# A change to a kernel

A Trainium2 kernel in Tile for eight cores. Each change is traced through the code before it is run; then its result is given, and at the end why.

## The inputs

From the reference program:

~~~python
D_MODEL = 1024
BATCH = 1
SEQ = 256
DEPTH = 1
DIFF_HEADS = D_MODEL // 256
DIFF_QK_DIM = 64
DIFF_V_DIM = 2 * DIFF_QK_DIM
DIFF_WIDTH = DIFF_HEADS * DIFF_V_DIM
MOBA_HEADS = D_MODEL // 128
MOBA_HEAD_DIM = 64
MOBA_WIDTH = MOBA_HEADS * MOBA_HEAD_DIM
MOBA_BLOCK = 256
MOBA_TOPK = 3
MIX_WIDTH = DIFF_WIDTH + MOBA_WIDTH
Q_BLOCK = 128
DIFF_QK_COLS = DIFF_HEADS * 2 * DIFF_QK_DIM
IN_COLS = 2 * DIFF_QK_COLS + DIFF_WIDTH + 3 * MOBA_WIDTH
REL_BUCKETS = 32
REL_MAX_DIST = 128
N_BIAS_COLS = 2 * DIFF_HEADS + MOBA_HEADS
PEER_HEADS = 8
PEER_NKEYS = 128
PEER_N_EXPERTS = PEER_NKEYS * PEER_NKEYS
PEER_KEY_DIM = 128
PEER_TOPK = 16
PEER_CHUNK = 128
NORM_EPS = 1e-6
NEG_INF = -1e30
kernel_name = 'hymba_diffattn_moba_peer_block'
_drawn_inputs = setup_float32
def setup_float32(seed: int = 0) -> dict:
    key = jax.random.key(0)
    ks = jax.random.split(key, 18)
    D = D_MODEL
    f32 = jnp.float32
    nrm = lambda k, shape, s: jax.random.normal(k, shape, f32) * s
    return {
        'x': nrm(ks[0], (BATCH, SEQ, D), 1.0),
        'c': nrm(ks[1], (BATCH, D), 1.0),
        'rel_bias': nrm(ks[2], (REL_BUCKETS, N_BIAS_COLS), 0.5),
        'w_ada': nrm(ks[3], (DEPTH, D, 6 * D), D ** -0.5),
        'b_ada': nrm(ks[4], (DEPTH, 6 * D), 0.02),
        'norm1_g': 1.0 + nrm(ks[5], (DEPTH, D), 0.05),
        'w_in': nrm(ks[6], (DEPTH, D, IN_COLS), D ** -0.5),
        'diff_lambda': nrm(ks[7], (DEPTH, 4, DIFF_QK_DIM), 0.1),
        'diff_subln_g': 1.0 + nrm(ks[8], (DEPTH, DIFF_V_DIM), 0.05),
        'w_out': nrm(ks[9], (DEPTH, MIX_WIDTH, D), MIX_WIDTH ** -0.5),
        'norm2_g': 1.0 + nrm(ks[10], (DEPTH, D), 0.05),
        'peer_wq': nrm(ks[11], (DEPTH, D, PEER_HEADS * 2 * PEER_KEY_DIM), D ** -0.5),
        'peer_keys': nrm(ks[12], (DEPTH, PEER_HEADS, 2, PEER_NKEYS, PEER_KEY_DIM), PEER_KEY_DIM ** -0.5),
        'peer_u': nrm(ks[13], (DEPTH, PEER_N_EXPERTS, D), D ** -0.5),
        'peer_v': nrm(ks[14], (DEPTH, PEER_N_EXPERTS, D), PEER_HEADS ** -0.5),
        'final_g': 1.0 + nrm(ks[15], (D,), 0.05),
    }
def setup_float32(seed=0):
    import zlib
    import numpy as np
    out = dict(_drawn_inputs(seed))
    spreads = {}
    factors = {}
    for name, (base, spread) in spreads.items():
        noise = np.random.default_rng([zlib.crc32(name.encode()), seed]).standard_normal(out[name].shape)
        drawn = base * np.exp(spread * noise) if base else spread * noise
        out[name] = __import__('jax').numpy.asarray(drawn.astype(out[name].dtype))
    for name, factor in factors.items():
        out[name] = (out[name] * factor).astype(out[name].dtype)
    return out
def setup_inputs():
    return {k: jnp.asarray(v).astype(jnp.bfloat16) for k, v in setup_float32(0).items()}
~~~

## The kernel

This version passes the check below.

~~~python
import math
import ml_dtypes
import numpy as np
import concourse.bass as bass
from concourse import mybir
BF = mybir.dt.bfloat16
F32 = mybir.dt.float32
I32 = mybir.dt.int32
U32 = mybir.dt.uint32
U16 = mybir.dt.uint16
ALU = mybir.AluOpType
ACT = mybir.ActivationFunctionType
AX = mybir.AxisListType
EPS = 1e-6
CORES = ("core_a", "core_b", "hbm")
def input_shard_spec():
    return {
        "c": (None, CORES),
        "w_ada": (None, CORES, None),
        "w_out": (None, None, CORES),
        "peer_wq": (None, None, CORES),
        "peer_keys": (None, CORES, None, None, None),
        "peer_u": (None, CORES, None),
        "peer_v": (None, CORES, None),
        "final_g": (CORES,),
    }
def _bucket(n):
    n = np.asarray(n)
    nf = np.maximum(n, 1).astype(np.float32)
    large = 16 + (np.log(nf / np.float32(16)) / np.float32(math.log(8.0)) * np.float32(16)).astype(np.int32)
    return np.where(n < 16, n, np.minimum(large, 31))
def _constants():
    blob = np.zeros((128, 640), np.float32)
    blob[:, :128] = np.eye(128)
    blob[:, 512:640] = np.eye(128)[::-1]
    for i in range(383):
        dist = 255 - i
        row = 32 if dist < 0 else int(_bucket(dist))
        blob[row, 128 + i] = 1.0
    flags = np.zeros((8, 18), np.float32)
    for r in range(8):
        g, par = r // 2, r % 2
        f = 1.0 - par
        flags[r, 0:4] = [1.0, f, 0.0, 1.0 - f]
        flags[r, 4:8] = [0.0, 0.0, f, f]
        flags[r, 8:10] = [f, 1.0 - f]
        flags[r, 10 + r] = 1.0
    bf = ml_dtypes.bfloat16
    return blob.astype(bf), flags
def kernel(tc, ins, outs):
    nc = tc.nc
    v, a, g, pe, sp = nc.vector, nc.scalar, nc.gpsimd, nc.tensor, nc.sync
    out = outs[0]
    blob_np, flags_np = _constants()
    blob_d = nc.inline_tensor(blob_np, name="k_blob")
    flags_d = nc.inline_tensor(flags_np, name="k_flags")
    def after(x, y):
        tc.add_manual_dep(
            x.ins, y.ins.name,
            mybir.DependencyInfo(mybir.DependencyClass.Sync, mybir.DependencyReason.DATA),
            reason="issue order of loads",
        )
    from contextlib import ExitStack
    with ExitStack() as st:
        P = st.enter_context(tc.sbuf_pool(name="sb", bufs=1))
        UP = st.enter_context(tc.sbuf_pool(name="up", bufs=4))
        PS = st.enter_context(tc.psum_pool(name="ps", bufs=1))
        DR = st.enter_context(tc.tile_pool(name="dr", bufs=1, space=bass.MemoryType.DRAM))
        shares = {"xt": "sA", "O10": "sA", "xn": "sB", "O20": "sB", "wqT": "sC", "O11": "sC",
                  "xT": "sD", "O21": "sD", "wada": "sE", "Ag": "sE", "hT": "sF", "WA0": "sF", "win": "sG", "WA1": "sG",
                  "dg": "sH", "ot0": "sH", "junk2": "sI", "ot1": "sI", "rb": "sJ", "rs2": "sJ",
                  "wq": "sK", "h2n": "sK", "wS1": "sK", "wk": "sM", "wS0": "sM",
                  "oc": "sN", "g2b": "sN", "pr": "sO", "yS0": "sO", "wo": "sP", "yS1": "sP", "spk0": "spk", "spk1": "spk", "sp20": "sp2", "sp21": "sp2"}
        def T(shape, dt, name):
            return P.tile(shape, dt, name=name, tag=shares.get(name, name))
        def mm_ps(shape=(128, 512), dt=F32):
            return PS.tile(list(shape), dt, tag="mm", bufs=4, name="mm")
        def tr_ps(shape=(128, 1024), dt=BF):
            return PS.tile(list(shape), dt, tag="tr", bufs=2, name="tr")
        E = mybir.EngineType
        st.enter_context(tc.manual_schedule(engines={E.PE, E.DVE, E.Activation, E.Pool, E.SP}))
        mp1 = T([128, 16], F32, "mp1"); mr1 = T([128, 8, 16], F32, "mr1")
        mp2 = T([128, 24], F32, "mp2"); mr2 = T([128, 8, 24], F32, "mr2")
        mp3 = T([128, 8], F32, "mp3"); mr3 = T([128, 8, 8], F32, "mr3")
        atT = T([128, 256], BF, "atT"); atA = T([128, 8, 256], BF, "atA")
        x1b = T([128, 256], BF, "x1b"); x1A = T([128, 8, 256], BF, "x1A")
        ssS = T([1, 256], F32, "ssS"); ssA = T([8, 256], F32, "ssA")
        eS = [T([48, 8, 16], BF, f"eS{t}") for t in range(2)]
        eR = [T([128, 3, 16], BF, f"eR{t}") for t in range(2)]
        wS = [None, None]
        wR = [T([128, 8, 16, 16], BF, f"wR{t}") for t in range(2)]
        yS = [None, None]
        yR = [T([128, 8, 128], BF, f"yR{t}") for t in range(2)]
        fS = [T([128, 66], I32, f"fS{t}") for t in range(2)]
        fR = [T([128, 8, 66], I32, f"fR{t}") for t in range(2)]
        shared = [mr1, mr2, mr3, atA, x1A, ssA, *eR, *wR, *yR, *fR]
        cc = st.enter_context(tc.collective(
            replica_groups=[list(range(8))], shared_outs=[s[:] for s in shared], sems=len(shared)))
        sem_of = {id(s): cc.sems[i] for i, s in enumerate(shared)}
        def xchg(dst, src, dst_ap=None, src_ap=None, **pat):
            s = sem_of[id(dst)]
            d = dst[:] if dst_ap is None else dst_ap
            inc = cc.remote_dma_broadcast_einops(d, src[:] if src_ap is None else src_ap, remote_sem=s, **pat)
            cc.wait_inc(s, inc, acquire=[dst[:]])
        AG = dict(repeat="R p f -> S p R f")
        blob = T([128, 640], BF, "blob")
        rows = T([64, 128], BF, "rows")
        relx = T([33, 16], BF, "relx")
        ccol = T([128, 1], BF, "ccol")
        xt = T([128, 2, 1024], BF, "xt")
        wada = T([128, 6144], BF, "wada")
        a.dma_start(out=ccol[:], in_=ins["c"].rearrange("o p -> p o"))
        a.dma_start(out=relx[0:32, :], in_=ins["rel_bias"][:, :])
        a.preload_act_table_set("natural_log_exp_and_others")
        for t in range(2):
            sp.dma_start(out=xt[:, t, :], in_=ins["x"][0, t * 128:(t + 1) * 128, :])
        sp.dma_start(out=blob[:], in_=blob_d[:, :])
        sp.dma_start(out=wada[:, 0:2048], in_=ins["w_ada"][0, :, 0:2048])
        g.memset(relx[32:33, :], -1e30)
        g.dma_start(out=rows[0:48, :], in_=ins["b_ada"][0].rearrange("(k c) -> k c", c=128))
        g.dma_start(out=rows[48:56, :], in_=ins["norm1_g"][0].rearrange("(k c) -> k c", c=128))
        g.dma_start(out=rows[56:64, :], in_=ins["norm2_g"][0].rearrange("(k c) -> k c", c=128))
        pid = sp.partition_id()
        win = T([128, 3, 8, 128], BF, "win")
        cb = pid * 64 + (pid % 2) * 1472
        wview = ins["w_in"][0].rearrange("(k p) c -> p k c", p=128)
        L = {}
        def load_win(j):
            L["win", j] = sp.dma_start(out=win[:, j, :, :], in_=wview[:, :, bass.ds(cb + j * 512, 128)])
        load_win(0)
        flg = T([128, 18], F32, "flg")
        sp.dma_start(out=flg[:], in_=flags_d[bass.ds(pid, 1), :].broadcast_to([128, 18]))
        lamt = T([128, 4, 64], BF, "lamt")
        g.dma_start(out=lamt[:], in_=ins["diff_lambda"].rearrange("o a b -> o (a b)").broadcast_to([128, 256]).rearrange("p (a b) -> p a b", a=4))
        subc = T([128, 1], BF, "subc")
        g.dma_start(out=subc[:], in_=ins["diff_subln_g"].rearrange("o p -> p o"))
        idn = blob[:, 0:128]
        oneh = blob[0:33, 128:512]
        flip = blob[:, 512:640]
        col = T([128, 2, 128], I32, "col")
        g.iota(col[:], [[0, 2], [1, 128]], base=0, channel_multiplier=0)
        iof = T([128, 128, 16], BF, "iof")
        g.iota(iof[:], [[1, 128], [0, 16]], base=0, channel_multiplier=0, allow_small_or_imprecise_dtypes=True)
        epsc = T([128, 1], F32, "epsc"); v.memset(epsc[:], EPS)
        onc = T([128, 128], BF, "onc"); v.memset(onc[:], 1.0)
        on8 = T([8, 128], F32, "on8"); v.memset(on8[:], 1.0)
        qz = T([128, 2, 256], BF, "qz"); v.memset(qz[:], 0.0)
        warm = T([128, 512], BF, "warm"); v.memset(warm[:], 0.0)
        lnh = T([128, 1], F32, "lnh"); v.memset(lnh[:], math.log(0.5))
        def keep_clock(n):
            for _ in range(n):
                pe.matmul(PS.tile([128, 512], F32, tag="y", bufs=2, name="y")[:], warm[:, 0:128], warm[:], start=True, stop=True)
        keep_clock(7)
        ec = T([128, 1], F32, "ec"); cs = T([128, 1], BF, "cs")
        ss1 = T([128, 2], F32, "ss1"); rs1 = T([128, 2], F32, "rs1")
        junk = T([128, 1024], BF, "junk")
        junk2 = T([128, 1024], BF, "junk2")
        a.activation(ec[:], ccol[:], ACT.Exp, bias=0.0, scale=-1.0)
        a.activation(junk[:], xt[:, 0, :], ACT.Square, accum_out=ss1[:, 0:1])
        v.tensor_scalar(ec[:], ec[:], 1.0, None, ALU.add)
        v.reciprocal(ec[:], ec[:])
        v.tensor_tensor(cs[:], ec[:], ccol[:], ALU.mult)
        v.scalar_tensor_tensor(junk2[:], xt[:, 1, :], 1.0, xt[:, 1, :], ALU.mult, ALU.mult, accum_out=ss1[:, 1:2])
        relp = T([33, 16], BF, "relp")
        rv = relp[:].rearrange("p (g q m) -> p g q m", g=4, q=2)
        v.tensor_copy(rv[:, :, 0, :], relx[:, 0:8].rearrange("p (m g) -> p g m", m=2))
        v.tensor_copy(rv[:, :, 1, :], relx[:, 8:16].rearrange("p (g m) -> p g m", g=4))
        def rstd(t, n, dst, ssum):
            a.activation(dst, ssum, ACT.Ln, bias=epsc[0:dst.shape[0], :], scale=1.0 / n)
            a.activation(dst, dst, ACT.Exp, bias=0.0, scale=-0.5)
        xn = T([128, 2, 1024], BF, "xn")
        pxt = []
        def norm_x(t):
            rstd(t, 1024, rs1[:, t:t + 1], ss1[:, t:t + 1])
            v.tensor_scalar(xn[:, t, :], xt[:, t, :], rs1[:, t:t + 1], None, ALU.mult)
        def transpose_x(t):
            pt = tr_ps()
            for k in range(8):
                pe.transpose(pt[:, k * 128:(k + 1) * 128], xn[:, t, k * 128:(k + 1) * 128], idn)
            pxt.append(pt)
        rc = T([128, 64], F32, "rc")
        m1 = T([16, 384], BF, "m1")
        xT = T([128, 8, 256], BF, "xT")
        norm_x(0)
        pb = mm_ps()
        pe.matmul(pb[0:16, 0:384], relp[:], oneh, start=True, stop=True)
        a.copy(m1[:], pb[0:16, 0:384])
        norm_x(1)
        keep_clock(1)
        transpose_x(0)
        pm = mm_ps()
        for j in range(16):
            pe.matmul(pm[:, j:j + 1], wada[:, j * 128:(j + 1) * 128], cs[:], start=True, stop=True)
        a.copy(xT[:, :, 0:128], pxt[0][:].rearrange("p (k c) -> p k c", k=8))
        send1 = v.tensor_copy(mp1[:], pm[:, 0:16])
        xchg(mr1, mp1, **AG)
        prow = mm_ps((128, 1024), BF)
        pe.transpose(prow[:, 0:64], rows[:], idn[0:64, 0:64])
        transpose_x(1)
        v.tensor_copy(rc[:], prow[:, 0:64])
        v.tensor_copy(xT[:, :, 128:256], pxt[1][:].rearrange("p (k c) -> p k c", k=8))
        scr = DR.tile([16 * 384], BF, name="scr")
        bt = T([128, 2, 256], BF, "bt")
        sp.dma_start(out=scr[:].rearrange("(m i) -> m i", m=16), in_=m1[:])
        load_win(1)
        after(L["win", 1], send1)
        wv2 = scr[bass.ds(pid * 768, 767)].unsqueeze(0)
        sp.dma_start(out=bt[:], in_=bass.AP(tensor=wv2.tensor, offset=wv2.offset, ap=[[1, 128], [384, 2], [1, 256]]))
        load_win(2)
        for c0, c1 in ((2048, 4096), (4096, 5120)):
            sp.dma_start(out=wada[:, c0:c1], in_=ins["w_ada"][0, :, c0:c1])
        uview = ins["peer_u"][0].rearrange("(k p) c -> p k c", p=128)
        Uc = []
        def load_u(j):
            u = UP.tile([128, 2, 1024], BF, name="uc")
            L["u", j] = sp.dma_start(out=u[:], in_=uview[:, 2 * j:2 * j + 2, :])
            Uc.append(u)
        load_u(0)
        xs = T([128, 2, 128], BF, "xs")
        sp.dma_start(out=xs[:], in_=ins["x"][0].rearrange("(t p) c -> p t c", p=128)[:, :, bass.ds(pid * 128, 128)])
        wq = T([128, 8, 256], BF, "wq")
        L["wq"] = sp.dma_start(out=wq[:], in_=ins["peer_wq"][0].rearrange("(k p) c -> p k c", p=128))
        keys = T([128, 2, 128], BF, "keys")
        sp.dma_start(out=keys[:], in_=ins["peer_keys"][0, 0].rearrange("s n d -> n s d"))
        wo = T([128, 8, 128], BF, "wo")
        sp.dma_start(out=wo[:], in_=ins["w_out"][0].rearrange("(k p) c -> p k c", p=128))
        fgb = T([128, 128], BF, "fgb")
        g.dma_start(out=fgb[:], in_=ins["final_g"][:].unsqueeze(0).broadcast_to([128, 128]))
        mod1 = T([128, 16], F32, "mod1")
        v.tensor_reduce(mod1[:], mr1[:].rearrange("p r j -> p j r"), AX.X, ALU.add)
        v.tensor_tensor(mod1[:], mod1[:], rc[:, 0:16], ALU.add)
        gs1 = T([128, 8], F32, "gs1")
        v.scalar_tensor_tensor(gs1[:], mod1[:, 8:16], 1.0, rc[:, 48:56], ALU.add, ALU.mult)
        hT = T([128, 8, 256], BF, "hT")
        kT = T([128, 256], BF, "kT"); vt = T([128, 2, 128], BF, "vt")
        for k in range(8):
            if k in (2, 5, 7):
                a.activation(hT[:, k, :], xT[:, k, :], ACT.Identity, bias=mod1[:, k:k + 1], scale=gs1[:, k:k + 1])
            else:
                v.tensor_scalar(hT[:, k, :], xT[:, k, :], gs1[:, k:k + 1], mod1[:, k:k + 1], ALU.mult, ALU.add)
        keep_clock(2)
        pqk = [mm_ps(), mm_ps()]
        for j in range(2):
            for k in range(8):
                pe.matmul(pqk[j][:, 0:256], win[:, j, k, :], hT[:, k, :], start=(k == 0), stop=(k == 7))
        lprod = T([128, 2, 64], F32, "lprod"); lsum = T([128, 2], F32, "lsum")
        lv = lamt[:].rearrange("p (u w) d -> p u w d", u=2)
        v.tensor_tensor(lprod[:], lv[:, :, 0, :], lv[:, :, 1, :], ALU.mult)
        v.tensor_reduce(lsum[:], lprod[:], AX.X, ALU.add)
        a.activation(lsum[:], lsum[:], ACT.Exp)
        nlam = T([128, 1], F32, "nlam")
        v.scalar_tensor_tensor(nlam[:], lsum[:, 1:2], -0.2, lsum[:, 0:1], ALU.add, ALU.subtract)
        alp = T([128, 2, 2], F32, "alp")
        av = alp[:].rearrange("p n m -> p (n m)")
        v.scalar_tensor_tensor(av, flg[:, 4:8], nlam[:], flg[:, 0:4], ALU.mult, ALU.add)
        gcol = T([128, 1], F32, "gcol")
        v.tensor_scalar(gcol[:], subc[:], 0.8, None, ALU.mult)
        v.tensor_scalar(gcol[:], gcol[:], flg[:, 8:9], flg[:, 9:10], ALU.mult, ALU.add)
        nf = T([128, 1], F32, "nf")
        v.tensor_scalar(nf[:], flg[:, 8:9], -0.5, None, ALU.mult)
        a.mul(qz[64:128, 1, :], pqk[0][64:128, 0:256], 0.125)
        a.mul(qz[0:64, 0, :], pqk[0][0:64, 0:256], 0.125)
        v.tensor_copy(kT[:], pqk[1][:, 0:256])
        pv = mm_ps()
        def v_proj(t):
            for k in range(8):
                pe.matmul(pv[:, t * 128:(t + 1) * 128], hT[:, k, t * 128:(t + 1) * 128], win[:, 2, k, :],
                          start=(k == 0), stop=(k == 7))
        nm = T([128, 2, 2], F32, "nm"); Z = T([128, 2, 2], F32, "Z")
        pr = T([128, 2, 2, 256], BF, "pr")
        def logits(qt, m, dst):
            W = 256 if qt else 128
            pe.matmul(dst, flip, bt[:, m, 256 - W:256], start=True, stop=False)
            pe.matmul(dst, qz[:, m, qt * 128:(qt + 1) * 128], kT[:, 0:W], start=False, stop=True)
        def exps(qt, m, src):
            a.activation(pr[:, qt, m, 0:src.shape[-1]], src, ACT.Exp, bias=nm[:, qt, m:m + 1], scale=1.0,
                         accum_out=Z[:, qt, m:m + 1])
        for m in range(2):
            lg = mm_ps()
            logits(1, m, lg[:, 0:256])
            v.tensor_reduce(nm[:, 1, m:m + 1], lg[:, 0:256], AX.X, ALU.max, negate=True)
            exps(1, m, lg[:, 0:256])
        lg = mm_ps()
        lv0 = lg[:, 0:256].rearrange("p (m k) -> p m k", m=2)
        for m in range(2):
            logits(0, m, lv0[:, m, :])
        v.tensor_reduce(nm[:, 0, :], lv0, AX.X, ALU.max, negate=True)
        for m in range(2):
            exps(0, m, lv0[:, m, :])
        v_proj(0)
        v_proj(1)
        v.tensor_copy(vt[:], pv[:, 0:256].rearrange("p (t c) -> p t c", t=2))
        kyT = T([128, 2, 128], BF, "kyT"); wqT = T([128, 2, 1024], BF, "wqT"); wk = T([128, 8, 256], BF, "wk")
        def wq_transpose(s, eng):
            pw = tr_ps()
            for k in range(8):
                pe.transpose(pw[:, k * 128:(k + 1) * 128], wq[:, k, s * 128:(s + 1) * 128], idn)
            (a.copy if eng is a else v.tensor_copy)(wqT[:, s, :], pw[:])
        def key_transpose():
            pky = mm_ps((128, 1024), BF)
            for s in range(2):
                pe.transpose(pky[:, s * 128:(s + 1) * 128], keys[:, s, :], idn)
            a.copy(kyT[:], pky[:, 0:256].rearrange("p (s n) -> p s n", s=2))
        def wk_fold(kk, eng):
            pw = PS.tile([128, 512], F32, tag="y", bufs=2, name="y")
            for k in range(2 * kk, 2 * kk + 2):
                for s in range(2):
                    o = (k - 2 * kk) * 256 + s * 128
                    pe.matmul(pw[:, o:o + 128], wqT[:, s, k * 128:(k + 1) * 128], kyT[:, s, :], start=True, stop=True)
            (a.copy if eng is a else v.tensor_copy)(wk[:, 2 * kk:2 * kk + 2, :].rearrange("p k c -> p (k c)"), pw[:])
        UT = T([128, 16, 8, 128], BF, "UT")
        def u_transpose(e, eng, in_y=False, bank=tr_ps):
            pu = PS.tile([128, 1024], BF, tag="y", bufs=2, name="yt") if in_y else bank((128, 1024), BF)
            for k in range(8):
                pe.transpose(pu[:, k * 128:(k + 1) * 128], Uc[e // 2][:, e % 2, k * 128:(k + 1) * 128], idn)
            dst = UT[:, e, :, :].rearrange("p k c -> p (k c)")
            if eng is None:
                return dst, pu
            (a.copy if eng is a else v.tensor_copy)(dst, pu[:])
        early = []
        rz = T([128, 2, 2], F32, "rz")
        cf = T([128, 2, 2, 2], F32, "cf")
        pT = T([128, 6, 128], BF, "pT")
        po = {}
        oc = T([128, 2, 2, 2, 64], F32, "oc")
        oa = T([128, 2, 128], F32, "oa")
        ocv = oc[:].rearrange("p t n m c -> p t n (m c)")
        so = T([128, 2], F32, "so")
        order = {1: [(0, 0), (0, 1), (1, 0), (1, 1)], 0: [(0, 0), (1, 0)]}
        pps = {}
        def p_transpose(qt):
            pp = tr_ps()
            for i, (n, kt) in enumerate(order[qt]):
                pe.transpose(pp[:, i * 128:(i + 1) * 128], pr[:, qt, n, kt * 128:(kt + 1) * 128], idn)
            o, w = (0, 4) if qt else (4, 2)
            (v.tensor_copy if qt else a.copy)(pT[:, o:o + w, :], pp[:, 0:w * 128].rearrange("p (i c) -> p i c", i=w))
        def coef(qt):
            v.reciprocal(rz[:, qt, :], Z[:, qt, :])
            v.tensor_tensor(cf[:, qt, :, :], rz[:, qt, :].unsqueeze(2).broadcast_to([128, 2, 2]), alp[:], ALU.mult)
        def p_v(qt):
            base = 0 if qt else 4
            po[qt] = mm_ps()
            pov = po[qt][:, 0:256].rearrange("p (n c) -> p n c", n=2)
            for n in range(2):
                its = [(base + i, kt) for i, (n_, kt) in enumerate(order[qt]) if n_ == n]
                for j, (i, kt) in enumerate(its):
                    pe.matmul(pov[:, n, :], pT[:, i, :], vt[:, kt, :], start=(j == 0), stop=(j == len(its) - 1))
        def mix_o(qt):
            v.tensor_tensor(oc[:, qt].rearrange("p n m c -> p (n m) c"),
                            po[qt][:, 0:256].rearrange("p (x c) -> p x c", c=64),
                            cf[:, qt].rearrange("p n m -> p (n m)").unsqueeze(2).broadcast_to([128, 4, 64]), ALU.mult)
            v.tensor_tensor(oa[:, qt, :], ocv[:, qt, 0, :], ocv[:, qt, 1, :], ALU.add)
            v.scalar_tensor_tensor(junk[:, qt * 128:(qt + 1) * 128], oa[:, qt, :], 1.0, oa[:, qt, :], ALU.mult, ALU.mult,
                                   accum_out=so[:, qt:qt + 1])
        p_transpose(1)
        p_transpose(0)
        coef(1)
        p_v(1)
        coef(0)
        mix_o(1)
        p_v(0)
        mix_o(0)
        pm2 = mm_ps()
        for j in range(24):
            pe.matmul(pm2[:, j:j + 1], wada[:, (16 + j) * 128:(17 + j) * 128], cs[:], start=True, stop=True)
        v.tensor_copy(mp2[:], pm2[:, 0:24])
        xchg(mr2, mp2, **AG)
        xsT = T([128, 256], F32, "xsT")
        pxs = mm_ps((128, 1024), BF)
        for e in range(2):
            early.append(u_transpose(e, None, e == 0, mm_ps))
        keep_clock(2)
        a.activation(so[:], so[:], ACT.Ln, bias=epsc[:], scale=1.0 / 128)
        a.activation(so[:], so[:], ACT.Exp, bias=0.0, scale=nf[:])
        on = T([128, 2, 128], BF, "on")
        pon = tr_ps()
        v.tensor_scalar(on[:, 0, :], oa[:, 0, :], so[:, 0:1], None, ALU.mult)
        a.activation(on[:, 1, :], oa[:, 1, :], ACT.Copy, bias=0.0, scale=so[:, 1:2])
        for t in range(2):
            pe.transpose(pon[:, t * 128:(t + 1) * 128], on[:, t, :], idn)
        for t in range(2):
            pe.transpose(pxs[:, t * 128:(t + 1) * 128], xs[:, t, :], idn)
        send2 = v.tensor_scalar(atT[:], pon[:, 0:256], gcol[:], None, ALU.mult)
        xchg(atA, atT, **AG)
        load_u(1)
        after(L["u", 1], send2)
        load_u(2)
        key_transpose()
        wq_transpose(0, a)
        wq_transpose(1, a)
        keep_clock(2)
        mod2 = T([128, 24], F32, "mod2")
        v.tensor_reduce(mod2[:], mr2[:].rearrange("p r j -> p j r"), AX.X, ALU.add)
        v.tensor_tensor(mod2[:], mod2[:], rc[:, 16:40], ALU.add)
        gs2 = T([128, 8], F32, "gs2")
        v.scalar_tensor_tensor(gs2[:], mod2[:, 16:24], 1.0, rc[:, 56:64], ALU.add, ALU.mult)
        sh2 = mod2[:, 8:16]
        sh2b = T([128, 8], BF, "sh2b")
        own8 = T([128, 2, 8], F32, "own8"); own = T([128, 2], F32, "own")
        v.tensor_tensor(own8[:, 0, :], mod2[:, 0:8], flg[:, 10:18], ALU.mult)
        v.tensor_tensor(own8[:, 1, :], gs2[:], flg[:, 10:18], ALU.mult)
        v.tensor_reduce(own[:], own8[:], AX.X, ALU.add)
        g1o, gs2o = own[:, 0:1], own[:, 1:2]
        g12 = T([128, 1], F32, "g12")
        v.tensor_tensor(g12[:], g1o, gs2o, ALU.mult)
        v.tensor_copy(xsT[:], pxs[:, 0:256])
        xsg = T([128, 256], F32, "xsg")
        v.tensor_scalar(xsg[:], xsT[:], gs2o, None, ALU.mult)
        v.tensor_copy(sh2b[:], sh2)
        v.tensor_copy(early[0][0], early[0][1][:])
        px = mm_ps()
        for s in range(8):
            kc = (s % 2) * 4 + s // 2
            pe.matmul(px[:, 0:256], wo[:, kc, :], atA[:, s, :], start=(s == 0), stop=(s == 7))
        x1f = T([128, 256], F32, "x1f"); sq = T([128, 256], BF, "sq")
        v.scalar_tensor_tensor(x1b[:], px[:, 0:256], g12[:], xsg[:], ALU.mult, ALU.add)
        xchg(x1A, x1b, **AG)
        v.scalar_tensor_tensor(x1f[:], px[:, 0:256], g1o, xsT[:], ALU.mult, ALU.add)
        a.activation(sq[:], x1f[:], ACT.Square)
        wk_fold(0, a)
        wk_fold(1, a)
        pss = mm_ps()
        pe.matmul(pss[0:1, 0:256], onc[:, 0:1], sq[:], start=True, stop=True)
        send4 = v.tensor_copy(ssS[:], pss[0:1, 0:256])
        xchg(ssA, ssS, repeat="R p f -> S (R p) f")
        wk_fold(2, v)
        wk_fold(3, a)
        swk = T([1, 256], BF, "swk")
        psw = mm_ps()
        for k in range(8):
            pe.matmul(psw[0:1, 0:256], sh2b[:, k:k + 1], wk[:, k, :], start=(k == 0), stop=(k == 7))
        a.copy(early[1][0], early[1][1][:])
        a.copy(swk[:], psw[0:1, 0:256])
        idf = T([128, 128], F32, "idf"); v.tensor_copy(idf[:], idn)
        load_u(3)
        after(L["u", 3], send4)
        sp.dma_start(out=wada[:, 5120:6144], in_=ins["w_ada"][0, :, 5120:6144])
        load_u(4)
        V = T([128, 16, 1024], BF, "V")
        vview = ins["peer_v"][0].rearrange("(k p) c -> p k c", p=128)
        prev = [L["u", 3], L["u", 4]]
        def load_v(j):
            L["v", j] = sp.dma_start(out=V[:, 2 * j:2 * j + 2, :], in_=vview[:, 2 * j:2 * j + 2, :])
            after(L["v", j], prev[-2])
            prev.append(L["v", j])
        load_v(0)
        load_v(1)
        for j in range(5, 8):
            load_u(j)
            prev.append(L["u", j])
            load_v(j - 3)
        for j in range(5, 8):
            load_v(j)
        g2b = T([128, 1024], BF, "g2b")
        dg = T([128, 8, 128], BF, "dg")
        mod3 = T([128, 8], F32, "mod3")
        prs = mm_ps()
        pe.matmul(prs[:, 0:256], on8[:], ssA[:], start=True, stop=True)
        prc = mm_ps()
        for t in range(2):
            pe.matmul(prc[:, t:t + 1], ssA[:, t * 128:(t + 1) * 128], on8[:, 0:1], start=True, stop=True)
        lnr = T([128, 256], F32, "lnr"); rs2 = T([128, 256], BF, "rs2")
        std = T([1, 256], BF, "std")
        a.activation(lnr[:], prs[:, 0:256], ACT.Ln, bias=epsc[:], scale=1.0 / 1024)
        a.activation(rs2[:], lnr[:], ACT.Exp, bias=0.0, scale=-0.5)
        a.activation(std[:], lnr[0:1, :], ACT.Exp, bias=0.0, scale=0.5)
        rsh = T([128, 2], F32, "rsh")
        a.activation(rsh[:], prc[:, 0:2], ACT.Ln, bias=epsc[:], scale=1.0 / 1024)
        a.activation(rsh[:], rsh[:], ACT.Exp, bias=lnh[:], scale=-0.5)
        a.preload_act_table_set("gelu_and_others")
        ps_s = [mm_ps(), mm_ps()]
        for t in range(2):
            for k in range(8):
                pe.matmul(ps_s[t][:, 0:256], x1A[:, k, t * 128:(t + 1) * 128], wk[:, k, :], start=(k == 0), stop=False)
            pe.matmul(ps_s[t][:, 0:256], std[:, t * 128:(t + 1) * 128], swk[:], start=False, stop=True)
        h2n = T([128, 8, 256], BF, "h2n"); h2T = T([128, 8, 256], BF, "h2T")
        for q in range(4):
            v.tensor_tensor(h2n[:, 2 * q:2 * q + 2, :], x1A[:, 2 * q:2 * q + 2, :],
                            rs2[:].unsqueeze(1).broadcast_to([128, 2, 256]), ALU.mult)
            for k in (2 * q, 2 * q + 1):
                v.tensor_scalar(h2T[:, k, :], h2n[:, k, :], sh2[:, k:k + 1], None, ALU.add)
        rects = [(0, 1, 16), (1, 3, 8), (4, 4, 3), (8, 8, 1)]
        NCD = 60
        def route(t):
            spk = T([128, 2, 128], F32, f"spk{t}")
            v.scalar_tensor_tensor(spk[:].bitcast(I32), ps_s[t][:, 0:256].rearrange("p (s n) -> p s n", s=2).bitcast(I32), -128, col[:],
                                   ALU.bitwise_and, ALU.bitwise_or)
            ve = T([128, 2, 2, 16], F32, f"ve{t}")
            sp2 = T([128, 2, 128], F32, f"sp2{t}")
            for s in range(2):
                v.max(ve[:, s, 0, 0:8], spk[:, s, :])
                v.match_replace(sp2[:, s, :], ve[:, s, 0, 0:8], spk[:, s, :], -3e38)
                v.max(ve[:, s, 0, 8:16], sp2[:, s, :])
            yield
            iu = T([128, 2, 16], I32, f"iu{t}")
            v.tensor_scalar(iu[:], ve[:, :, 0, :].bitcast(I32), 127, None, ALU.bitwise_and)
            v.tensor_scalar(ve[:, 0, 1, :], iu[:, 0, :], 128.0, 128.0, ALU.mult, ALU.add)
            v.tensor_copy(ve[:, 1, 1, :], iu[:, 1, :])
            cd = T([128, 2, NCD], F32, f"cd{t}")
            off = 0
            for (k1, n1, n2) in rects:
                v.tensor_tensor(cd[:, :, off:off + n1 * n2].rearrange("p w (x y) -> p w x y", x=n1),
                                ve[:, 0, :, k1:k1 + n1].unsqueeze(3).broadcast_to([128, 2, n1, n2]),
                                ve[:, 1, :, 0:n2].unsqueeze(2).broadcast_to([128, 2, n1, n2]), ALU.add)
                off += n1 * n2
            cv = cd[:, 0, :]
            c8 = T([128, 16], F32, f"c8{t}"); cr = T([128, NCD], F32, f"cr{t}")
            v.max(c8[:, 0:8], cv)
            v.match_replace(cr[:], c8[:, 0:8], cv, -3e38)
            v.max(c8[:, 8:16], cr[:])
            tau = c8[:, 15:16]
            hm = T([128, 1], F32, f"hm{t}")
            v.tensor_scalar(hm[:], c8[:, 0:1], rsh[:, t:t + 1], -1.0, ALU.mult, ALU.mult)
            th = T([128, NCD], F32, f"th{t}")
            a.activation(th[:], cv, ACT.Tanh, bias=hm[:], scale=rsh[:, t:t + 1])
            pk_ = T([128, NCD], F32, f"pk{t}")
            v.tensor_copy(pk_[:].bitcast(U16).rearrange("p (n w) -> p n w", w=2)[:, :, 1], cd[:, 1, :])
            yield
            den = T([128, NCD], F32, f"den{t}"); ex = T([128, NCD], F32, f"ex{t}")
            v.tensor_scalar(den[:], th[:], -1.0, 1.0, ALU.mult, ALU.add)
            v.reciprocal(den[:], den[:])
            v.scalar_tensor_tensor(ex[:], th[:], 1.0, den[:], ALU.add, ALU.mult)
            exm = T([128, NCD], F32, f"exm{t}"); zz = T([128, 1], F32, f"zz{t}")
            v.scalar_tensor_tensor(exm[:], cv, tau, ex[:], ALU.is_ge, ALU.mult, accum_out=zz[:])
            v.reciprocal(zz[:], zz[:])
            v.tensor_scalar(pk_[:].bitcast(BF).rearrange("p (n w) -> p n w", w=2)[:, :, 0], exm[:], zz[:], None, ALU.mult)
            pkm = T([128, NCD], F32, f"pkm{t}")
            v.scalar_tensor_tensor(pkm[:], cv, tau, pk_[:], ALU.is_ge, ALU.mult)
            p16 = T([128, 16], F32, f"p16{t}"); pr2 = T([128, NCD], F32, f"pr2{t}")
            v.max(p16[:, 0:8], pkm[:])
            v.match_replace(pr2[:], p16[:, 0:8], pkm[:], 0.0)
            v.max(p16[:, 8:16], pr2[:])
            hi = p16[:].bitcast(U16).rearrange("p (n w) -> p n w", w=2)[:, :, 1]
            eu = T([128, 2, 16], U16, f"eu{t}")
            v.tensor_scalar(eu[:, 0, :], hi, 7, None, ALU.logical_shift_right)
            v.tensor_scalar(eu[:, 1, :], hi, 127, None, ALU.bitwise_and)
            eg = T([128, 3, 16], BF, f"eg{t}")
            v.tensor_scalar(eg[:, 0, :], eu[:, 0, :], -1.0, None, ALU.add)
            v.tensor_copy(eg[:, 1, :], eu[:, 1, :])
            v.tensor_copy(eg[:, 2, :], p16[:].bitcast(BF).rearrange("p (n w) -> p n w", w=2)[:, :, 0])
            yield
            pe_t = mm_ps((128, 1024), BF)
            pe.transpose(pe_t[0:48, 0:128], eg[:].rearrange("p q k -> p (q k)"), idn)
            yield
            a.copy(eS[t][:], pe_t[0:48, 0:128].rearrange("p (c j) -> p c j", c=8))
            xchg(eR[t], eS[t], rearrange="R (q k) S t -> S (R k) q t", sizes={"k": 16})
        Os = {}
        def build_o(t):
            O1 = T([128, 128, 16], BF, f"O1{t}"); O2 = T([128, 128, 16], BF, f"O2{t}")
            Os[t] = (O1, O2)
            def bc(q):
                return eR[t][:, q, :].unsqueeze(1).broadcast_to([128, 128, 16])
            v.tensor_tensor(O2[:], iof[:], bc(1), ALU.is_equal)
            v.tensor_tensor(O2[:], O2[:], bc(2), ALU.mult)
            v.tensor_tensor(O1[:], iof[:], bc(0), ALU.is_equal)
        def build_w(t, eng):
            O1, O2 = Os[t]
            wS[t] = T([128, 8, 16, 16], BF, f"wS{t}")
            wv = wS[t][:].rearrange("p c a j -> p (c a) j")
            for b in range(4):
                pw = PS.tile([128, 512], F32, tag="y", bufs=2, name="y")
                for j in range(4):
                    pe.matmul(pw[:, j * 128:(j + 1) * 128], O2[:, :, 4 * b + j], O1[:, :, 4 * b + j], start=True, stop=True)
                src = pw[:].rearrange("p (j i) -> p i j", j=4)
                (a.copy if eng is a else v.tensor_copy)(wv[:, :, 4 * b:4 * b + 4], src)
                if b < 3:
                    yield
            xchg(wR[t], wS[t], dst_ap=wR[t][:].rearrange("p c a j -> p c (a j)"),
                 src_ap=wS[t][:].rearrange("p c a j -> p c (a j)"), rearrange="R p S f -> S p R f")
        Ag = T([128, 16, 256], BF, "Ag")
        def u_part(e):
            pu = mm_ps()
            for k in range(8):
                pe.matmul(pu[:, 0:256], UT[:, e, k, :], h2T[:, k, :], start=(k == 0), stop=(k == 7))
            a.activation(Ag[:, e, :], pu[:, 0:256], ACT.Gelu)
        WA = [T([128, 16, 128], BF, f"WA{t}") for t in range(2)]
        def weigh(t, q0=0, q1=4):
            for q in range(q0, q1):
                es = slice(4 * q, 4 * q + 4)
                v.tensor_tensor(WA[t][:, es, :].rearrange("p e (c j) -> p e c j", c=8),
                                Ag[:, es, t * 128:(t + 1) * 128].rearrange("p e (c j) -> p e c j", c=8),
                                wR[t][:, :, es, :].rearrange("p c e j -> p e c j"), ALU.mult)
        r0, r1 = route(0), route(1)
        w0, w1 = build_w(0, a), build_w(1, v)
        def unit(e):
            if e + 5 < 16:
                u_transpose(e + 5, a)
            u_part(e)
        def done(gen):
            for _ in gen:
                pass
        def gate_row(hh):
            pg = mm_ps()
            pe.matmul(pg[:], onc[:], dg[:, 4 * hh:4 * hh + 4, :].rearrange("p k c -> p (k c)"), start=True, stop=True)
            a.copy(g2b[:, hh * 512:(hh + 1) * 512], pg[:])
        u_transpose(2, a)
        next(r0)
        u_transpose(3, a)
        u_transpose(4, a)
        unit(0)
        unit(1)
        pm3 = mm_ps()
        for j in range(8):
            pe.matmul(pm3[:, j:j + 1], wada[:, (40 + j) * 128:(41 + j) * 128], cs[:], start=True, stop=True)
        a.copy(mp3[:], pm3[:, 0:8])
        xchg(mr3, mp3, **AG)
        next(r0)
        next(r1)
        next(r0)
        for e in range(2, 6):
            unit(e)
        v.tensor_reduce(mod3[:], mr3[:].rearrange("p r j -> p j r"), AX.X, ALU.add)
        v.tensor_tensor(mod3[:], mod3[:], rc[:, 40:48], ALU.add)
        next(r1)
        next(r0)
        done(r0)
        for k in range(8):
            g.tensor_scalar(dg[:, k, :], idn, mod3[:, k:k + 1], None, ALU.mult)
        unit(6)
        unit(7)
        next(r1)
        unit(8)
        unit(9)
        next(r1)
        done(r1)
        build_o(0)
        build_o(1)
        next(w0)
        next(w0)
        unit(10)
        next(w0)
        done(w0)
        unit(11)
        gate_row(0)
        unit(12)
        gate_row(1)
        unit(13)
        next(w1)
        next(w1)
        unit(14)
        weigh(0, 0, 3)
        next(w1)
        done(w1)
        unit(15)
        weigh(0, 3, 4)
        py = {}
        a.preload_act_table_set("natural_log_exp_and_others")
        def v_part(t, c0, n):
            if c0 == 0:
                yS[t] = T([128, 8, 128], BF, f"yS{t}")
            if t == 0:
                p = PS.tile([128, 512], F32, tag="y", bufs=2, name="y")
            else:
                p = tr_ps((128, 512), F32)
            for e in range(16):
                pe.matmul(p[:, 0:n], WA[t][:, e, :], V[:, e, c0:c0 + n], start=(e == 0), stop=(e == 15))
            v.tensor_tensor(yS[t][:].rearrange("p c d -> p (c d)")[:, c0:c0 + n], p[:, 0:n], g2b[:, c0:c0 + n], ALU.mult)
        p2s = {}
        def sum_x(t):
            p2s[t] = mm_ps()
            pe.matmul(p2s[t][:, 0:128], x1f[:, t * 128:(t + 1) * 128], idf[:], start=True, stop=False)
        def sum_y(t):
            p2 = p2s[t]
            for s in range(8):
                pe.matmul(p2[:, 0:128], idn, yR[t][:, s, :], start=False, stop=(s == 7))
            a.activation(junk[:, 0:128], p2[:, 0:128], ACT.Square, accum_out=fS[t][:, 64:65].bitcast(F32))
            v.tensor_tensor(fS[t][:].bitcast(BF)[:, 0:128], p2[:, 0:128], fgb[:], ALU.mult)
            xchg(fR[t], fS[t], **AG)
        def finish(t):
            tot = T([128, 1], F32, f"tot{t}")
            v.tensor_reduce(tot[:], fR[t][:].bitcast(F32)[:, :, 64:65].rearrange("p r o -> p o r"), AX.X, ALU.add)
            a.activation(tot[:], tot[:], ACT.Ln, bias=epsc[:], scale=1.0 / 1024)
            a.activation(tot[:], tot[:], ACT.Exp, bias=0.0, scale=-0.5)
            ot = T([128, 8, 128], BF, f"ot{t}")
            v.tensor_scalar(ot[:], fR[t][:].bitcast(BF)[:, :, 0:128], tot[:], None, ALU.mult)
            sp.dma_start(out=out[0, t * 128:(t + 1) * 128, :], in_=ot[:].rearrange("p r d -> p (r d)"))
        for t in range(2):
            v.memset(fS[t][:, 65:66], 0)
        weigh(1)
        v_part(0, 0, 512)
        v_part(0, 512, 512)
        xchg(yR[0], yS[0], rearrange="R p S f -> S p R f")
        sum_x(0)
        sum_x(1)
        v_part(1, 0, 512)
        sum_y(0)
        v_part(1, 512, 256)
        finish(0)
        v_part(1, 768, 256)
        xchg(yR[1], yS[1], rearrange="R p S f -> S p R f")
        sum_y(1)
        finish(1)
~~~

## The check

Each version is built for the chip and then run in the instruction-level simulator with its race detector on. The run must end, and the outputs must be finite and agree with the reference within bounds. A version can fail by a data race, a semaphore race, a deadlock, NaN or inf, wrong values, a read of memory that it has not written, or a refusal by the build. The simulator fills memory that was never written with NaN and refuses most reads of bytes that still belong to an earlier tile. Tile gives a tile its slot at its first write; tiles of one tag take their slots in the order in which the code first writes them, while other ready work may be reordered; a deadlock over slots is found when the kernel is built. The race detector takes semaphore waits and drains, with what follows from them, as order. Queue order serves between TensorE's matmuls and transposes, except in the row-tile case below; on another engine it does not order a compute instruction's write after an earlier compute instruction's read, whatever the distance. It also counts as data races, when nothing orders them, two engines on one PSUM bank and 32-partition quadrant, reads included; two matmuls from different row tiles of one tiling mode into one bank and quadrant; and two Pool instructions in which different Q7 cores both read or both write the same 16 partitions, the cores being counted from each operand's start partition. A wait on an engine's compute instruction covers its earlier compute instructions. Most reads of SBUF or PSUM bytes last written under another tensor's name are refused, padding included.

## Change 1, to the kernel above

~~~diff
--- before.py
+++ after.py
@@ -103,7 +103,7 @@
             inc = cc.remote_dma_broadcast_einops(d, src[:] if src_ap is None else src_ap, remote_sem=s, **pat)
             cc.wait_inc(s, inc, acquire=[dst[:]])
         AG = dict(repeat="R p f -> S p R f")
-        blob = T([128, 640], BF, "blob")
+        blob = T([128, 512], BF, "blob")
         rows = T([64, 128], BF, "rows")
         relx = T([33, 16], BF, "relx")
         ccol = T([128, 1], BF, "ccol")
@@ -111,11 +111,13 @@
         wada = T([128, 6144], BF, "wada")
         a.dma_start(out=ccol[:], in_=ins["c"].rearrange("o p -> p o"))
         a.dma_start(out=relx[0:32, :], in_=ins["rel_bias"][:, :])
+        idt = T([128, 128], BF, "idt")
+        a.dma_start(out=idt[:], in_=blob_d[:, 0:128])
         a.preload_act_table_set("natural_log_exp_and_others")
         for t in range(2):
             sp.dma_start(out=xt[:, t, :], in_=ins["x"][0, t * 128:(t + 1) * 128, :])
-        sp.dma_start(out=blob[:], in_=blob_d[:, :])
         sp.dma_start(out=wada[:, 0:2048], in_=ins["w_ada"][0, :, 0:2048])
+        sp.dma_start(out=blob[:], in_=blob_d[:, 128:640])
         g.memset(relx[32:33, :], -1e30)
         g.dma_start(out=rows[0:48, :], in_=ins["b_ada"][0].rearrange("(k c) -> k c", c=128))
         g.dma_start(out=rows[48:56, :], in_=ins["norm1_g"][0].rearrange("(k c) -> k c", c=128))
@@ -134,9 +136,9 @@
         g.dma_start(out=lamt[:], in_=ins["diff_lambda"].rearrange("o a b -> o (a b)").broadcast_to([128, 256]).rearrange("p (a b) -> p a b", a=4))
         subc = T([128, 1], BF, "subc")
         g.dma_start(out=subc[:], in_=ins["diff_subln_g"].rearrange("o p -> p o"))
-        idn = blob[:, 0:128]
-        oneh = blob[0:33, 128:512]
-        flip = blob[:, 512:640]
+        idn = idt[:]
+        oneh = blob[0:33, 0:384]
+        flip = blob[:, 384:512]
         col = T([128, 2, 128], I32, "col")
         g.iota(col[:], [[0, 2], [1, 128]], base=0, channel_multiplier=0)
         iof = T([128, 128, 16], BF, "iof")
@@ -160,11 +162,11 @@
         v.tensor_scalar(ec[:], ec[:], 1.0, None, ALU.add)
         v.reciprocal(ec[:], ec[:])
         v.tensor_tensor(cs[:], ec[:], ccol[:], ALU.mult)
-        v.scalar_tensor_tensor(junk2[:], xt[:, 1, :], 1.0, xt[:, 1, :], ALU.mult, ALU.mult, accum_out=ss1[:, 1:2])
         relp = T([33, 16], BF, "relp")
         rv = relp[:].rearrange("p (g q m) -> p g q m", g=4, q=2)
         v.tensor_copy(rv[:, :, 0, :], relx[:, 0:8].rearrange("p (m g) -> p g m", m=2))
         v.tensor_copy(rv[:, :, 1, :], relx[:, 8:16].rearrange("p (g m) -> p g m", g=4))
+        v.scalar_tensor_tensor(junk2[:], xt[:, 1, :], 1.0, xt[:, 1, :], ALU.mult, ALU.mult, accum_out=ss1[:, 1:2])
         def rstd(t, n, dst, ssum):
             a.activation(dst, ssum, ACT.Ln, bias=epsc[0:dst.shape[0], :], scale=1.0 / n)
             a.activation(dst, dst, ACT.Exp, bias=0.0, scale=-0.5)
@@ -182,9 +184,6 @@
         m1 = T([16, 384], BF, "m1")
         xT = T([128, 8, 256], BF, "xT")
         norm_x(0)
-        pb = mm_ps()
-        pe.matmul(pb[0:16, 0:384], relp[:], oneh, start=True, stop=True)
-        a.copy(m1[:], pb[0:16, 0:384])
         norm_x(1)
         keep_clock(1)
         transpose_x(0)
@@ -194,6 +193,9 @@
         a.copy(xT[:, :, 0:128], pxt[0][:].rearrange("p (k c) -> p k c", k=8))
         send1 = v.tensor_copy(mp1[:], pm[:, 0:16])
         xchg(mr1, mp1, **AG)
+        pb = mm_ps()
+        pe.matmul(pb[0:16, 0:384], relp[:], oneh, start=True, stop=True)
+        a.copy(m1[:], pb[0:16, 0:384])
         prow = mm_ps((128, 1024), BF)
         pe.transpose(prow[:, 0:64], rows[:], idn[0:64, 0:64])
         transpose_x(1)
@@ -248,16 +250,6 @@
         v.tensor_tensor(lprod[:], lv[:, :, 0, :], lv[:, :, 1, :], ALU.mult)
         v.tensor_reduce(lsum[:], lprod[:], AX.X, ALU.add)
         a.activation(lsum[:], lsum[:], ACT.Exp)
-        nlam = T([128, 1], F32, "nlam")
-        v.scalar_tensor_tensor(nlam[:], lsum[:, 1:2], -0.2, lsum[:, 0:1], ALU.add, ALU.subtract)
-        alp = T([128, 2, 2], F32, "alp")
-        av = alp[:].rearrange("p n m -> p (n m)")
-        v.scalar_tensor_tensor(av, flg[:, 4:8], nlam[:], flg[:, 0:4], ALU.mult, ALU.add)
-        gcol = T([128, 1], F32, "gcol")
-        v.tensor_scalar(gcol[:], subc[:], 0.8, None, ALU.mult)
-        v.tensor_scalar(gcol[:], gcol[:], flg[:, 8:9], flg[:, 9:10], ALU.mult, ALU.add)
-        nf = T([128, 1], F32, "nf")
-        v.tensor_scalar(nf[:], flg[:, 8:9], -0.5, None, ALU.mult)
         a.mul(qz[64:128, 1, :], pqk[0][64:128, 0:256], 0.125)
         a.mul(qz[0:64, 0, :], pqk[0][0:64, 0:256], 0.125)
         v.tensor_copy(kT[:], pqk[1][:, 0:256])
@@ -287,6 +279,16 @@
         v.tensor_reduce(nm[:, 0, :], lv0, AX.X, ALU.max, negate=True)
         for m in range(2):
             exps(0, m, lv0[:, m, :])
+        nlam = T([128, 1], F32, "nlam")
+        v.scalar_tensor_tensor(nlam[:], lsum[:, 1:2], -0.2, lsum[:, 0:1], ALU.add, ALU.subtract)
+        alp = T([128, 2, 2], F32, "alp")
+        av = alp[:].rearrange("p n m -> p (n m)")
+        v.scalar_tensor_tensor(av, flg[:, 4:8], nlam[:], flg[:, 0:4], ALU.mult, ALU.add)
+        gcol = T([128, 1], F32, "gcol")
+        v.tensor_scalar(gcol[:], subc[:], 0.8, None, ALU.mult)
+        v.tensor_scalar(gcol[:], gcol[:], flg[:, 8:9], flg[:, 9:10], ALU.mult, ALU.add)
+        nf = T([128, 1], F32, "nf")
+        v.tensor_scalar(nf[:], flg[:, 8:9], -0.5, None, ALU.mult)
         v_proj(0)
         v_proj(1)
         v.tensor_copy(vt[:], pv[:, 0:256].rearrange("p (t c) -> p t c", t=2))
@@ -396,6 +398,7 @@
         v.scalar_tensor_tensor(gs2[:], mod2[:, 16:24], 1.0, rc[:, 56:64], ALU.add, ALU.mult)
         sh2 = mod2[:, 8:16]
         sh2b = T([128, 8], BF, "sh2b")
+        v.tensor_copy(sh2b[:], sh2)
         own8 = T([128, 2, 8], F32, "own8"); own = T([128, 2], F32, "own")
         v.tensor_tensor(own8[:, 0, :], mod2[:, 0:8], flg[:, 10:18], ALU.mult)
         v.tensor_tensor(own8[:, 1, :], gs2[:], flg[:, 10:18], ALU.mult)
@@ -406,8 +409,13 @@
         v.tensor_copy(xsT[:], pxs[:, 0:256])
         xsg = T([128, 256], F32, "xsg")
         v.tensor_scalar(xsg[:], xsT[:], gs2o, None, ALU.mult)
-        v.tensor_copy(sh2b[:], sh2)
         v.tensor_copy(early[0][0], early[0][1][:])
+        qsh = T([128, 2], BF, "qsh"); swk = T([1, 256], BF, "swk")
+        pq = mm_ps()
+        for u in range(2):
+            for k in range(8):
+                pe.matmul(pq[:, u:u + 1], wq[:, k, u * 128:(u + 1) * 128], sh2b[:, k:k + 1], start=(k == 0), stop=(k == 7))
+        a.copy(qsh[:], pq[:, 0:2])
         px = mm_ps()
         for s in range(8):
             kc = (s % 2) * 4 + s // 2
@@ -417,20 +425,19 @@
         xchg(x1A, x1b, **AG)
         v.scalar_tensor_tensor(x1f[:], px[:, 0:256], g1o, xsT[:], ALU.mult, ALU.add)
         a.activation(sq[:], x1f[:], ACT.Square)
+        psw = mm_ps()
+        for u in range(2):
+            pe.matmul(psw[0:1, u * 128:(u + 1) * 128], qsh[:, u:u + 1], kyT[:, u, :], start=True, stop=True)
         wk_fold(0, a)
         wk_fold(1, a)
+        a.copy(swk[:], psw[0:1, 0:256])
         pss = mm_ps()
         pe.matmul(pss[0:1, 0:256], onc[:, 0:1], sq[:], start=True, stop=True)
         send4 = v.tensor_copy(ssS[:], pss[0:1, 0:256])
         xchg(ssA, ssS, repeat="R p f -> S (R p) f")
         wk_fold(2, v)
         wk_fold(3, a)
-        swk = T([1, 256], BF, "swk")
-        psw = mm_ps()
-        for k in range(8):
-            pe.matmul(psw[0:1, 0:256], sh2b[:, k:k + 1], wk[:, k, :], start=(k == 0), stop=(k == 7))
         a.copy(early[1][0], early[1][1][:])
-        a.copy(swk[:], psw[0:1, 0:256])
         idf = T([128, 128], F32, "idf"); v.tensor_copy(idf[:], idn)
         load_u(3)
         after(L["u", 3], send4)
@@ -583,9 +590,9 @@
         r0, r1 = route(0), route(1)
         w0, w1 = build_w(0, a), build_w(1, v)
         def unit(e):
-            if e + 5 < 16:
-                u_transpose(e + 5, a)
             u_part(e)
+            if e + 4 < 16:
+                u_transpose(e + 4, a)
         def done(gen):
             for _ in gen:
                 pass
@@ -594,29 +601,29 @@
             pe.matmul(pg[:], onc[:], dg[:, 4 * hh:4 * hh + 4, :].rearrange("p k c -> p (k c)"), start=True, stop=True)
             a.copy(g2b[:, hh * 512:(hh + 1) * 512], pg[:])
         u_transpose(2, a)
-        next(r0)
         u_transpose(3, a)
-        u_transpose(4, a)
-        unit(0)
-        unit(1)
         pm3 = mm_ps()
         for j in range(8):
             pe.matmul(pm3[:, j:j + 1], wada[:, (40 + j) * 128:(41 + j) * 128], cs[:], start=True, stop=True)
         a.copy(mp3[:], pm3[:, 0:8])
         xchg(mr3, mp3, **AG)
         next(r0)
+        unit(0)
+        unit(1)
+        next(r0)
         next(r1)
         next(r0)
-        for e in range(2, 6):
+        unit(2)
+        for e in range(3, 6):
             unit(e)
         v.tensor_reduce(mod3[:], mr3[:].rearrange("p r j -> p j r"), AX.X, ALU.add)
         v.tensor_tensor(mod3[:], mod3[:], rc[:, 40:48], ALU.add)
-        next(r1)
-        next(r0)
-        done(r0)
         for k in range(8):
             g.tensor_scalar(dg[:, k, :], idn, mod3[:, k:k + 1], None, ALU.mult)
         unit(6)
+        next(r0)
+        done(r0)
+        next(r1)
         unit(7)
         next(r1)
         unit(8)
~~~

### Trace

1. Hunks in order.
 - `blob` shrinks to `[128, 512]`; new tile `idt` `[128, 128]` bf16, loaded on the ACT queue.
 - The `blob` load moves after `wada[:, 0:2048]` and reads `blob_d[:, 128:640]`; `idn`, `oneh`, `flip` are re-indexed.
 - The `ss1[:, 1:2]` square moves after the `relp` copies on DVE.
 - `pb` and the `m1` copy move behind `pm`, `mp1` and the mr1 exchange (tag `mm`).
 - `nlam`, `alp`, `gcol`, `nf` move behind the softmax exps.
 - The `sh2b` copy moves up.
 - New `qsh`, `pq` (tag `mm`); `swk` now comes from `qsh` and `kyT`; `psw` moves before the folds.
 - `unit` does `u_part(e)` first, then `u_transpose(e + 4)`.
 - `pm3` and the mr3 exchange precede the units; the `r0`/`r1` steps shift; `dg` precedes eR0's exchange.

2. Constants. The host blob holds identity at 0..127, one-hot at 128+i for i<383, flip at 512..639. Loading from column 128 puts one-hot at 0..382 with column 383 zero, and flip at 384..511. `oneh = blob[0:33, 0:384]` and `flip = blob[:, 384:512]` match. `idt` is written whole by its DMA before any `idn` reader. Bytes per partition: -256 for `blob`, +256 for `idt`, and a 4-byte `qsh` plus padding; `swk` existed already. No space question arises.

3. First DVE and ACT stretch. Does `norm_x(1)` still get its sum? The `ss1[:, 1:2]` write precedes `rstd` in code, and Tile tracks that dependency. The `relp` copies read `relx`, whose row 32 comes from the Pool memset and the rest from a DMA; neither waits on DVE.

4. `pb` after `pm`. The `mm` tiles in first-write order are now pm, pb, prow: three of four slots. PE runs transpose_x(0), 16 matmuls into `pm`, `pb`, `prow`, transpose_x(1). `pb` needs `relp` and the `blob` DMA, which sits on SP ahead of anything waiting for compute. SP later waits for `m1` in the `scr` store; `m1` needs PE and ACT only, which need nothing queued behind that store. `load_win(1)` waits for `send1`, also upstream. No cycle.

5. Moved lambda work. First readers: `alp` in `coef(1)`, `nf` in the second `so` activation, `gcol` in `send2`. All stand after the new place. The moved DVE instructions need `lsum` (ACT, before the qz muls), `flg` and `subc` (DMAs). Nothing on PE that they need is behind them.

6. New `pq`. Stationary `wq[:, k, u*128:...]` is [128, 128] and moving `sh2b[:, k:k+1]` is [128, 1], both bf16 in SBUF; output is one fp32 PSUM column. Group u=0 closes all eight k before u=1 begins. The Trainium skill's PSUM page says a first matmul's flag clears bits over the bank but not data, so column 0 survives u=1's start. `sh2b` is written on DVE just after `sh2`. `wq` shares tag sK with `h2n`, whose first write comes much later and waits for these reads too.

7. Could `mm` slots deadlock here? First-write order: pm2, early[1], pxs, pky, pq, px, psw, pss. early[1] stays live until the late `a.copy(early[1][0], ...)`.
 At `pq`: early[1], pxs and pky may be live, and pm2 is released by the mp2 copy, so a slot exists.
 At `px`: early[1], pxs, pky, pq; pky is released by the ACT `kyT` copy issued before, needing only PE work already issued.
 At `psw`: early[1], pq, px and one freed by the `xsT` copy, which precedes `x1b` on DVE.
 At `pss`: early[1], px, psw; pq is freed by the `qsh` copy, which precedes `sq` on ACT.
 A strict rotation would give px early[1]'s slot and lock, but the old order pm2, early[1], pxs, pky, px, pss would likewise give pss early[1]'s slot, whose release lies behind fold 3 on PE, behind pss. That version builds, so slots come from the free set, as scheduling is described. This closes without a cycle.

8. `swk` values. `psw[0, u*128+n] = sum_d qsh[d,u] * kyT[d,u,n]`, and `qsh[d,u]` sums wq·sh2b over all 1024 inputs. The old form was sh2b times `wk`, where `wk` is wq folded with the same keys: same product, with bf16 rounding at `qsh` instead of at `wk`. Error size is comparable. `kyT` was written in key_transpose. ACT copies `swk` after folds 0 and 1, before `ps_s` reads it.

9. Units. `UT` 0,1 are early; 2,3 explicit; `unit(0)` to `unit(11)` give 4 to 15. `u_part(4)` in `unit(4)` follows transpose 4 in `unit(0)`; `u_part(15)` follows transpose 15 in `unit(11)`. `uc` has four slots: load_u(5) needs transposes 2,3 done, load_u(6) needs 4,5, load_u(7) needs 6,7; `unit(6)`'s transpose 10 is the first user of load 5. All releasing transposes precede.

10. `pm3` earlier. It reads `wada[:, 5120:6144]`, loaded on SP behind load_u(3), which takes the fourth `uc` slot and waits only for `send4`. load_u(4), behind it, needs the early transposes only. `Ag` shares sE with `wada`; with `pm3` first, `Ag`'s first write waits for PE work already issued, looser than before. `mm` at `pm3`: ps_s[0], ps_s[1], pm3, one spare for pu; ps_s[0] leaves in `next(r0)`, and pm3 in the mp3 copy.

11. Generator counts. r0: steps one, two, three before `unit(2)`, step four (`pe_t`) and `done` after `unit(6)`. r1: one before `unit(2)`, two after `done(r0)`, three after `unit(7)`, four after `unit(9)`, then `done`. Exchange order remains mr3, eR0, eR1. ps_s[1] lives across pu0 and pu1, leaving three slots. spk1 and sp21 take over slots whose last readers are in r0's first step.

12. Pool's `dg` waits on `mod3`, which waits on mr3. Each core sends mr3 before any `dg`, and its sending chain does not use `dg`, so no cross-core cycle. Semaphores are one per shared tile, with unchanged increments. `gate_row` still reads `dg` later.

13. Weighing. The riskiest new access is `pq`, an extra `mm` tile while early[1] is held; the `kyT`, `xsT` and `qsh` copies preceding their dependents close it. Residual risks are a numeric shift in routing from `qsh` rounding and slot handling at build. No fault was found, so the forecast is a pass.

Verdict before the run: it passes the check (chance of passing: 88 in 100).

### Result

The version passed the check.

## Why change 1 passed

A near version deadlocked:

~~~text
concourse.bass_interp.DeadlockException: Deadlock detected!
Tile Ag_677 (needed by I-719, InstActivation from kernel.py::582) is waiting for a slot of tag 'sE' of pool 'sb' (bufs=1); all of that tag's slots are held by wada_139.
Tile tr_814 (needed by I-815, InstMatmult from kernel.py::317) is waiting for a slot of tag 'tr' (without tag= or offset=, a tile's tag is its name) of pool 'ps' (bufs=2); all of that tag's slots are held by tr_720, tr_740.
Tile uc_619 (needed by I-620, InstDMACopy from kernel.py::218) is waiting for a slot of tag 'uc' (without tag= or offset=, a tile's tag is its name) of pool 'up' (bufs=4); all of that tag's slots are held by uc_605, uc_608, uc_613, uc_616.
[cut]
~~~

From that version to this one:

~~~diff
--- before.py
+++ after.py
@@ -603,4 +603,9 @@
         u_transpose(2, a)
         u_transpose(3, a)
+        pm3 = mm_ps()
+        for j in range(8):
+            pe.matmul(pm3[:, j:j + 1], wada[:, (40 + j) * 128:(41 + j) * 128], cs[:], start=True, stop=True)
+        a.copy(mp3[:], pm3[:, 0:8])
+        xchg(mr3, mp3, **AG)
         next(r0)
         unit(0)
@@ -610,9 +615,4 @@
         next(r0)
         unit(2)
-        pm3 = mm_ps()
-        for j in range(8):
-            pe.matmul(pm3[:, j:j + 1], wada[:, (40 + j) * 128:(41 + j) * 128], cs[:], start=True, stop=True)
-        a.copy(mp3[:], pm3[:, 0:8])
-        xchg(mr3, mp3, **AG)
         for e in range(3, 6):
             unit(e)
~~~

The tight place is tag `sE`: `Ag` and `wada` share one slot, so the first Gelu write in `u_part(0)` waits for `wada`'s last readers, the `pm3` matmuls. That sharing is in the code; the message confirms the wait.

Here the `pm3` loop is written before `unit(0)`. No PE work ahead of it needs an ACT copy queued behind that Gelu, so `wada` is released.

In the near version the loop stood after `unit(2)`. The Gelu of `unit(0)` (`Ag_677`, needed by I-719) stopped the ACT queue. The transposes of units 0 and 1, likely `tr_720` and `tr_740`, took both `tr` slots, and their `a.copy` stood behind the Gelu. `unit(2)`'s transpose, likely `tr_814`, then blocked PE before `pm3`. `uc_619`, likely `load_u(7)`, waited in turn for a slot whose transposes could not run.

The kernel before the change also wrote `pm3` after `unit(0)` and `unit(1)`. It was protected because `u_transpose` came before `u_part`: the copies of transposes 2 to 5 preceded the first Gelu, so only transpose 6 was left waiting for its copy before `pm3`, within two slots.

Tile finds this cycle while building, so nothing reaches a chip.

The trace in hindsight. The forecast was right. Step 10 decided it: `pm3` first means `Ag` waits only for PE work already issued. It did not count the two `tr` slots that make a later place fatal.

Step 4 is false at "`m1` needs PE and ACT only": `pb` reads `relp`, which two `v.tensor_copy` write on DVE. Those copies need only `relx`, so no cycle follows.

Step 13 weighs only new accesses when it names `pq`, and so leaves out the `pm3`/`Ag` order: the near version, differing only in where `pm3` stands, deadlocked.

Step 7 inferred from the earlier version's build that slots come from the free set; the pass agrees with that for this build, and it settles step 13's doubt about `qsh` rounding within the check's bounds.

To carry over. When transposes or matmuls are reordered around the first write of a tile that shares a one-slot tag, find the old tile's last reader and count how many PE tiles before it need copies queued behind that first write.
